# Two-branch gated attention layer with output projection, residual and layer norm

A Trainium2 kernel in Tile, and a series of changes to it. Each change is traced through the code, then its result is given.

The kernel splits activations and weights into a rounded part and a remainder (`xh`/`xl`, `wh`/`wl`). TensorE sums three products of these parts in PSUM, while SyncE loads `raw` tiles and ScalarE and VectorE do the splitting in `prefetch`. A skewed loop of eleven passes runs the attention: pass `i` makes the queries of pair `i`, the scores of pair `i - 1`, the normalisation and transposes of pair `i - 2`, and the product with `vv` of pair `i - 3`. The bias tile `toep` is gathered from a DRAM tile `rd`, and `kall` holds block-diagonal keys whose opposite halves are zero. Gated projections, the output product and a layer norm follow. Tile's tracked dependencies and the slot counts of each tag order the engines.

## The inputs

The reference program's inputs, by name, type and shape:

~~~text
x: float32 [1, 256, 1024]
w_in: float32 [1, 1024, 5376]
b_gate: float32 [1, 2048]
sinks: float32 [1, 8]
rel_table: float32 [32, 16]
w_out_a: float32 [1, 512, 1024]
w_out_b: float32 [1, 512, 1024]
w_out: float32 [1, 1024, 1024]
ln_gamma: float32 [1, 1024]
ln_beta: float32 [1, 1024]
~~~

## The kernel

This version passes the check below.

~~~python
import math
from contextlib import ExitStack
import numpy as np
import concourse.bass as bass
import concourse.tile as tile
from concourse import mybir
from concourse.masks import make_identity
from concourse._compat import with_exitstack
F32 = mybir.dt.float32
F32R = mybir.dt.float32r
BF16 = mybir.dt.bfloat16
AF = mybir.ActivationFunctionType
ALU = mybir.AluOpType
P = 128
S = 256
D = 1024
NK = D // P
HD = 64
NB = 32
WINDOW = 128
NEG = -1e30
BIG = 3.0e38
ALPHA = 2.0 ** 0.25
LN_EPS = 1e-5
SCALE = HD ** -0.5
RL = 384
RW = 8 * RL
KA, QA, KQB, ZA, ZB, GA, GB = 0, 1, 5, 13, 17, 21, 29
WARM = 10
RAWS = 5
LEAD = 6
@with_exitstack
def hybrid_layer(ctx: ExitStack, tc: tile.TileContext, xT, x2, w_t, w_v, w_a, w_b, w_o,
                 b_gate, sinks, table, onehot, gamma, beta, out):
    nc = tc.nc
    const = ctx.enter_context(tc.tile_pool(name="const", bufs=1))
    wp = ctx.enter_context(tc.tile_pool(name="wp", bufs=1))
    work = ctx.enter_context(tc.tile_pool(name="work", bufs=2))
    psum = ctx.enter_context(tc.tile_pool(name="psum", bufs=1, space=bass.MemoryType.PSUM))
    dram = ctx.enter_context(tc.tile_pool(name="dram", bufs=1, space=bass.MemoryType.DRAM))
    ctx.enter_context(tc.manual_schedule())
    banks = {"acc": 3, "sc": 2, "pt": 2, "o": 1}
    def bank(tag):
        return psum.tile([P, 512], F32, tag=tag, name=f"ps_{tag}", bufs=banks[tag])
    idle = const.tile([P, 512], BF16, name="idle")
    nc.vector.memset(idle, 0.0)
    warm = bank("o")
    for _ in range(WARM):
        nc.tensor.matmul(warm, idle[:, :P], idle, start=True, stop=True)
    tab = const.tile([NB + 1, 2 * P], F32, name="tab")
    oh = work.tile([NB + 1, 2, RL], F32, tag="res", name="oh")
    nc.gpsimd.memset(tab[NB:NB + 1, :], NEG)
    nc.gpsimd.dma_start(tab[:NB, :], table)
    nc.gpsimd.dma_start(oh, onehot)
    sink = const.tile([P, 8], F32, name="sink")
    nc.gpsimd.dma_start(sink, sinks)
    bg = const.tile([P, 16], F32, name="bg")
    nc.gpsimd.dma_start(bg, b_gate)
    ident = const.tile([P, P], F32, name="ident")
    make_identity(nc, ident)
    nsink = const.tile([P, 8], F32, name="nsink")
    nc.gpsimd.tensor_scalar_mul(nsink, sink, -1.0)
    eps = const.tile([P, 1], F32, name="eps")
    nc.gpsimd.memset(eps, LN_EPS)
    kall = const.tile([P, 3, 2, 2, S], F32R, tag="big12", name="kall")
    kbd = [(kall[:, i, 0], kall[:, i, 1]) for i in range(3)]
    nc.vector.memset(kall[:HD, :, :, 1, :].bitcast(F32), 0.0)
    nc.vector.memset(kall[HD:, :, :, 0, :].bitcast(F32), 0.0)
    xraw = const.tile([P, NK, S], F32, tag="x8", name="xraw")
    xh = const.tile([P, NK, S], F32R, name="xh")
    xl = const.tile([P, NK, S], F32R, name="xl")
    order = [("v", k) for k in range(NK)]
    order += [("t", t) for t in range(GA)]
    for g, w in ((GA, "a"), (GB, "b")):
        for c in range(8):
            order.append(("t", g + c))
            if c % 2 == 0:
                order.append((w, c // 2))
    order += [("o", k) for k in range(NK)]
    ready = {}
    cursor = 0
    def prefetch(upto):
        nonlocal cursor
        while cursor < min(upto, len(order)):
            kind, n = order[cursor]
            if kind == "v":
                nc.sync.dma_start(xraw[:, n, :], xT[:, n, :])
                nc.scalar.activation(xh[:, n, :], xraw[:, n, :], AF.Copy)
                nc.vector.tensor_sub(xl[:, n, :], xraw[:, n, :], xh[:, n, :].bitcast(F32))
            width = 640 if kind == "v" else 1024
            src = {"v": lambda: w_v[:, n, :], "t": lambda: w_t[n], "a": lambda: w_a[n], "b": lambda: w_b[n],
                   "o": lambda: w_o[n * P:(n + 1) * P, :]}[kind]()
            raw = wp.tile([P, 1024], F32, tag="raw", name="wraw", bufs=RAWS)
            nc.sync.dma_start(raw[:, :width], src)
            wh = wp.tile([P, 1024], F32R, tag="wh", name="wh", bufs=8)
            wl = wp.tile([P, 1024], F32R, tag="wl", name="wl", bufs=8)
            nc.scalar.activation(wh[:, :width], raw[:, :width], AF.Copy)
            nc.vector.tensor_sub(wl[:, :width], raw[:, :width], wh[:, :width].bitcast(F32))
            ready[kind, n] = wh, wl
            cursor += 1
    def weights(kind, n):
        prefetch(order.index((kind, n)) + 1 + LEAD)
        return ready[kind, n]
    def contract(acc, w, off, a, a0, n):
        (wh, wl), (ah, al) = w, a
        cols = [slice(off + k * P, off + (k + 1) * P) for k in range(n)]
        for k in range(n):
            nc.tensor.matmul(acc, wh[:, cols[k]], ah[:, a0 + k, :], start=(k == 0), stop=False)
            nc.tensor.matmul(acc, wh[:, cols[k]], al[:, a0 + k, :], start=False, stop=False)
        for k in range(n):
            nc.tensor.matmul(acc, wl[:, cols[k]], ah[:, a0 + k, :], start=False, stop=(k == n - 1))
    def project(t):
        w = weights("t", t)
        acc = bank("acc")[:, :S]
        contract(acc, w, 0, (xh, xl), 0, NK)
        return acc
    def keys(t, b):
        acc = project(t)
        h, l = kbd[b]
        for j in range(2):
            r = slice(j * HD, (j + 1) * HD)
            nc.scalar.activation(h[r, j, :], acc[r, :], AF.Copy)
            nc.vector.tensor_sub(l[r, j, :], acc[r, :], h[r, j, :].bitcast(F32))
    def queries(t):
        acc = project(t)
        qh = work.tile([P, S], F32R, name="qh")
        ql = work.tile([P, S], F32R, name="ql")
        nc.scalar.activation(qh, acc, AF.Copy, scale=SCALE)
        nc.vector.scalar_tensor_tensor(ql, acc, SCALE, qh.bitcast(F32), op0=ALU.mult, op1=ALU.subtract)
        return qh, ql
    def scores(q, b, heads, sinks_at):
        qh, ql = q
        kh, kl = kbd[b]
        pr = work.tile([P, 2, RL], F32, name="pr_", bufs=3)
        nm = work.tile([P, 4], F32, name="nm")
        sm = work.tile([P, 4], F32, name="sm")
        outs = []
        for blk in range(2):
            n = P * (blk + 1)
            o = bank("sc")[:, :2 * n].rearrange("p (j n) -> p j n", j=2)
            qs = slice(blk * P, (blk + 1) * P)
            nc.tensor.matmul(o, qh[:, qs], kh[:, :, :n], start=True, stop=False)
            nc.tensor.matmul(o, ql[:, qs], kh[:, :, :n], start=False, stop=False)
            nc.tensor.matmul(o, qh[:, qs], kl[:, :, :n], start=False, stop=True)
            for j in range(2):
                at = 2 * blk + j
                dst = pr[:, j, P * blk:P * blk + n]
                init = nsink[:, sinks_at + j:sinks_at + j + 1] if sinks_at is not None else BIG
                nc.vector.tensor_tensor_reduce(dst, o[:, j, :], toep[:, heads + j, S - n:], scale=-1.0, scalar=init,
                                               op0=ALU.add, op1=ALU.min, accum_out=nm[:, at:at + 1])
                nc.scalar.activation(dst, dst, AF.Exp, bias=nm[:, at:at + 1], scale=-1.0,
                                     accum_out=sm[:, at:at + 1])
                outs.append((dst, at))
        es = None
        if sinks_at is not None:
            es = work.tile([P, 4], F32, name="es")
            sk = sink[:, sinks_at:sinks_at + 2].unsqueeze(1).to_broadcast([P, 2, 2])
            nc.vector.tensor_tensor(es.rearrange("p (a b) -> p a b", a=2), nm.rearrange("p (a b) -> p a b", a=2), sk,
                                    op=ALU.add)
            nc.scalar.activation(es, es, AF.Exp)
        return pr, outs, sm, es
    def normalise(pr, outs, sm, es):
        if es is not None:
            nc.vector.tensor_add(sm, sm, es)
        rs = work.tile([P, 4], F32, name="rs")
        nc.vector.reciprocal(rs, sm)
        for dst, at in outs:
            nc.gpsimd.tensor_scalar_mul(dst, dst, rs[:, at:at + 1])
    def turn(pr):
        both = []
        for j in range(2):
            pt = bank("pt")
            for b in range(3):
                nc.tensor.transpose(pt[:, b * P:(b + 1) * P], pr[:, j, b * P:(b + 1) * P], ident)
            pts = work.tile([P, RL], F32, name="pts", bufs=4)
            if j == 0:
                nc.scalar.activation(pts, pt[:, :RL], AF.Copy)
            else:
                nc.vector.tensor_copy(pts, pt[:, :RL])
            both.append(pts)
        return both
    def attend(both, vcols, dst):
        o = bank("o")[:, :S]
        for part in range(2):
            for j, pts in enumerate(both):
                r = slice(j * HD, (j + 1) * HD)
                c = slice(vcols + j * HD, vcols + (j + 1) * HD)
                if part == 0:
                    nc.tensor.matmul(o[r, :], vv[:, 0, c], pts[:, :S], start=True, stop=False)
                else:
                    nc.tensor.matmul(o[r, P:], vv[:, 1, c], pts[:, S:], start=False, stop=True)
        nc.scalar.activation(dst, o, AF.Copy)
    rvec = work.tile([P, 2, RL], F32, tag="pr_", name="rvec", bufs=3)
    rd = dram.tile([2, 24 * RW], F32, name="rd")
    toep = const.tile([P, 16, S], F32, tag="big16", name="toep")
    for s in range(2):
        pr = bank("pt")
        nc.tensor.matmul(pr[:, :RL], tab[:, s * P:(s + 1) * P], oh[:, s, :], start=True, stop=True)
        nc.vector.tensor_copy(rvec[:, s, :], pr[:, :RL])
        nc.gpsimd.dma_start(rd[s, :16 * RW].rearrange("(p l) -> p l", p=P), rvec[:, s, :])
        nc.gpsimd.dma_start(rd[s, 16 * RW:].rearrange("(p l) -> p l", p=P // 2), rvec[:P // 2, s, :])
        for a in range(8):
            src = bass.AP(tensor=rd.tensor, offset=rd.offset + s * 24 * RW + a * (RW - 16) + 127,
                          ap=[[RW - 1, 16], [RL, 8], [1, S]])
            nc.gpsimd.dma_start(toep[16 * a:16 * a + 16, 8 * s:8 * s + 8, :], src)
    vv = const.tile([P, 2, 640], F32, name="vv")
    vacc = [[bank("acc")[:, :320] for _ in range(2)], [bank("sc")[:, :320] for _ in range(2)]]
    for k in range(NK):
        wh, wl = weights("v", k)
        for a, w, s0, s1 in ((xh, wh, k == 0, False), (xl, wh, False, False), (xh, wl, False, k == NK - 1)):
            for t in range(2):
                for c in range(2):
                    nc.tensor.matmul(vacc[t][c], a[:, k, t * P:(t + 1) * P], w[:, c * 320:(c + 1) * 320],
                                     start=s0, stop=s1)
    for t in range(2):
        for c in range(2):
            nc.scalar.activation(vv[:, t, c * 320:(c + 1) * 320], vacc[t][c], AF.Copy)
    yh = const.tile([P, 8, S], F32R, name="yh")
    yl = const.tile([P, 8, S], F32R, name="yl")
    ov = const.tile([P, 8, S], F32, tag="ov8", name="ov")
    def gate(i, acc):
        y = work.tile([P, S], F32, name="y")
        nc.scalar.activation(y, acc, AF.Silu)
        nc.vector.tensor_mul(y, ov[:, i, :], y)
        nc.scalar.activation(yh[:, i, :], y, AF.Copy)
        nc.vector.tensor_sub(yl[:, i, :], y, yh[:, i, :].bitcast(F32))
    queued, raised, turned = {}, {}, {}
    keys(KA, 0)
    for i in range(11):
        prefetch(order.index(("t", QA + i if i < 4 else KQB + 2 * (i - 4) if i < 8 else ZA + i - 8)) + 1 + LEAD)
        if 2 <= i < 10:
            normalise(*raised[i - 2])
        if 4 <= i < 8:
            keys(KQB + 2 * (i - 4), 1 + i % 2)
        if i >= 3:
            attend(turned[i - 3], 0 if i - 3 < 4 else P + (i - 7) * P, ov[:, i - 3, :])
        if i < 8:
            queued[i] = queries(QA + i if i < 4 else KQB + 2 * (i - 4) + 1)
        else:
            acc = project(ZA + i - 8)
        if 1 <= i < 9:
            n = i - 1
            raised[n] = scores(queued[n], 0 if n < 4 else 1 + n % 2, 2 * n, 2 * n if n < 4 else None)
        if 2 <= i < 10:
            turned[i - 2] = turn(raised[i - 2][0])
        if i >= 8:
            gate(i - 8, acc)
    for i in range(3, 8):
        gate(i, project(ZA + i))
    ga = const.tile([P, 8, S], F32, tag="big12", name="ga")
    mm = const.tile([P, 2, 8, S], F32R, tag="big16", name="mm")
    mh, ml = mm[:, 0], mm[:, 1]
    for br, (tiles, w_y) in enumerate(((GA, "a"), (GB, "b"))):
        for c in range(8):
            acc = project(tiles + c)
            sg = work.tile([P, S], F32, name="sg")
            at = 8 * br + c
            nc.scalar.activation(sg, acc, AF.Sigmoid, bias=bg[:, at:at + 1])
            w = weights(w_y, c // 2)
            acc = bank("acc")[:, :S]
            contract(acc, w, (c % 2) * 512, (yh, yl), 4 * br, 4)
            if br == 0:
                nc.vector.tensor_mul(ga[:, c, :], acc, sg)
            else:
                m = work.tile([P, S], F32, name="m")
                nc.vector.tensor_mul(m, acc, sg)
                nc.vector.tensor_add(m, m, ga[:, c, :])
                nc.scalar.activation(mh[:, c, :], m, AF.Copy)
                nc.vector.tensor_sub(ml[:, c, :], m, mh[:, c, :].bitcast(F32))
    xr = const.tile([P, 2, D], F32, tag="x8", name="xr")
    nc.sync.dma_start(xr, x2.rearrange("(t p) d -> p t d", p=P))
    gb = const.tile([P, 2, D], F32, tag="ov8", name="gb")
    nc.sync.dma_start(gb[:, 0, :], gamma.to_broadcast([P, D]))
    nc.sync.dma_start(gb[:, 1, :], beta.to_broadcast([P, D]))
    sd = work.tile([P, 1], F32, name="sd")
    nc.scalar.activation(sd, eps, AF.Sqrt)
    for t in range(2):
        ts = slice(t * P, (t + 1) * P)
        res = work.tile([P, D], F32, tag="res", name="res")
        st = work.tile([P, 4, 6], F32, name="st")
        def products(cuts):
            accs = [bank("acc" if t == 0 else "sc" if i < 2 else "pt")[:, :b - a] for i, (a, b) in enumerate(cuts)]
            for k in range(NK):
                wh, wl = weights("o", k)
                for a, w, s0, s1 in ((mh, wh, k == 0, False), (ml, wh, False, False), (mh, wl, False, k == NK - 1)):
                    for acc, (lo, hi) in zip(accs, cuts):
                        nc.tensor.matmul(acc, a[:, k, ts], w[:, lo:hi], start=s0, stop=s1)
            for acc, (lo, hi) in zip(accs, cuts):
                nc.vector.scalar_tensor_tensor(res[:, lo:hi], xr[:, t, lo:hi], ALPHA, acc, op0=ALU.mult, op1=ALU.add)
                for q in range(lo // S, hi // S):
                    nc.vector.bn_stats(st[:, q, :], res[:, q * S:(q + 1) * S])
        if t == 0:
            products([(0, 512), (512, 1024)])
        else:
            for cut in ((0, 512), (512, 768), (768, 1024)):
                products([cut])
        mv = work.tile([P, 2], F32, name="mv")
        nc.vector.bn_aggr(mv, st)
        sd = work.tile([P, 1], F32, name="sd")
        nc.scalar.activation(sd, mv[:, 1:2], AF.Sqrt, bias=eps)
        rstd = work.tile([P, 1], F32, name="rstd")
        nc.vector.reciprocal(rstd, sd)
        for lo, hi in ((0, 512), (512, 1024)):
            nc.vector.scalar_tensor_tensor(res[:, lo:hi], res[:, lo:hi], mv[:, 0:1], gb[:, 0, lo:hi],
                                           op0=ALU.subtract, op1=ALU.mult)
            nc.vector.scalar_tensor_tensor(res[:, lo:hi], res[:, lo:hi], rstd, gb[:, 1, lo:hi],
                                           op0=ALU.mult, op1=ALU.add)
            nc.sync.dma_start(out[ts, lo:hi], res[:, lo:hi])
def _bucket(n):
    n = np.maximum(n, 0)
    half = NB // 2
    nf = np.maximum(n, 1).astype(np.float32)
    large = half + (np.log(nf / half) / math.log(128 / half) * (NB - half)).astype(np.int32)
    return np.where(n < half, n, np.minimum(large, NB - 1))
def _onehot():
    u = np.arange(RL)
    dist = 255 - u
    oh = np.zeros((NB + 1, 2, RL), np.float32)
    for s, far in ((0, WINDOW), (1, S)):
        ok = (dist >= 0) & (dist < far)
        row = np.where(ok, _bucket(dist), NB)
        oh[row, s, u] = 1.0
    return oh
def kernel(x, w_in, b_gate, sinks, rel_table, w_out_a, w_out_b, w_out, ln_gamma, ln_beta):
    import concourse.bacc as _bacc
    from concourse.bass_utils import run_bass_kernel_spmd as _run
    arr = np.ascontiguousarray
    x = np.asarray(x)[0]
    w = np.asarray(w_in)[0]
    ends = np.cumsum([512, 128, 128, 512, 512, 512, 512, 512, 1024, 1024])
    qa, ka, va, za, qb, kb, vb, zb, g1, g2 = np.split(w, ends[:-1], axis=1)
    perm = np.concatenate([np.r_[i * HD:(i + 1) * HD, (i + 4) * HD:(i + 5) * HD] for i in range(4)])
    hperm = np.array([h for i in range(4) for h in (i, i + 4)])
    col = lambda a, i: a[:, i * P:(i + 1) * P]
    qa, za = qa[:, perm], za[:, perm]
    tiles = [ka] + [col(qa, i) for i in range(4)]
    for i in range(4):
        tiles += [col(kb, i), col(qb, i)]
    tiles += [col(a, i) for a in (za, zb) for i in range(4)]
    tiles += [col(a, i) for a in (g1, g2) for i in range(8)]
    w_t = arr(np.stack([t.reshape(NK, P, P).transpose(1, 0, 2).reshape(P, NK * P) for t in tiles]))
    w_v = arr(np.concatenate([va, vb], axis=1).reshape(NK, P, 640).transpose(1, 0, 2))
    def out_tiles(a):
        return arr(a.reshape(4, P, 4, 2, P).transpose(2, 1, 3, 0, 4).reshape(4, P, 1024))
    table = np.asarray(rel_table)
    table = arr(np.concatenate([np.tile(table[:, hperm], 16), np.tile(table[:, 8:], 16)], axis=1))
    named = {
        "xT": arr(x.T.reshape(NK, P, S).transpose(1, 0, 2)),
        "x2": arr(x),
        "w_t": w_t,
        "w_v": w_v,
        "w_a": out_tiles(np.asarray(w_out_a)[0][perm]),
        "w_b": out_tiles(np.asarray(w_out_b)[0]),
        "w_o": arr(np.asarray(w_out)[0]),
        "b_gate": arr(np.asarray(b_gate)[0].reshape(16, P).T),
        "sinks": arr(np.broadcast_to(np.asarray(sinks)[0][hperm], (P, 8))),
        "table": table,
        "onehot": _onehot(),
        "gamma": arr(np.asarray(ln_gamma)),
        "beta": arr(np.asarray(ln_beta)),
    }
    nc = _bacc.Bacc("TRN2", target_bir_lowering=False, num_devices=1)
    arrays, args = {}, []
    for name, a in named.items():
        arrays[f"in_{name}"] = a
        args.append(nc.dram_tensor(f"in_{name}", a.shape, mybir.dt.from_np(a.dtype), kind="ExternalInput").ap())
    o = nc.dram_tensor("out_0", (S, D), F32, kind="ExternalOutput").ap()
    with tile.TileContext(nc) as tc:
        hybrid_layer(tc, *args, o)
    r = _run(nc, [arrays], core_ids=[0])
    return r.results[0]["out_0"].reshape(1, S, D)
~~~

## The check

Each version is built for the chip and then run in the instruction-level simulator with its race detector on. The run must end, and the outputs must be finite and agree with the reference within bounds. A version can fail by a data race (a PSUM bank conflict among them), a semaphore race, a deadlock, NaN or inf, wrong values, a read of memory that it has not written, or a refusal by the build. The simulator fills memory that was never written with NaN and refuses most reads of bytes that still belong to an earlier tile. Tile gives a tile its slot at its first write; tiles of one tag take their slots in the order in which the code first writes them, while other ready work may be reordered; a deadlock over slots is found when the kernel is built.

## Change 1, to the kernel above

~~~diff
--- before.py
+++ after.py
@@ -212,6 +212,20 @@
                 for c in range(2):
                     nc.tensor.matmul(vacc[t][c], a[:, k, t * P:(t + 1) * P], w[:, c * 320:(c + 1) * 320],
                                      start=s0, stop=s1)
+        if k == 2:
+            rvec = work.tile([P, 2, RL], F32, tag="pr_", name="rvec", bufs=3)
+            rd = dram.tile([2, 24 * RW], F32, name="rd")
+            toep = const.tile([P, 16, S], F32, tag="big16", name="toep")
+            for s in range(2):
+                pr = bank("pt")
+                nc.tensor.matmul(pr[:, :RL], tab[:, s * P:(s + 1) * P], oh[:, s, :], start=True, stop=True)
+                nc.vector.tensor_copy(rvec[:, s, :], pr[:, :RL])
+                nc.gpsimd.dma_start(rd[s, :16 * RW].rearrange("(p l) -> p l", p=P), rvec[:, s, :])
+                nc.gpsimd.dma_start(rd[s, 16 * RW:].rearrange("(p l) -> p l", p=P // 2), rvec[:P // 2, s, :])
+                for a in range(8):
+                    src = bass.AP(tensor=rd.tensor, offset=rd.offset + s * 24 * RW + a * (RW - 16) + 127,
+                                  ap=[[RW - 1, 16], [RL, 8], [1, S]])
+                    nc.gpsimd.dma_start(toep[16 * a:16 * a + 16, 8 * s:8 * s + 8, :], src)
     for t in range(2):
         for c in range(2):
             nc.scalar.activation(vv[:, t, c * 320:(c + 1) * 320], vacc[t][c], AF.Copy)
~~~

The change builds `rvec`, `rd` and `toep` again inside the value-projection loop at `k == 2`, and keeps the earlier build. Two things are to be checked: whether the second `toep` can take its single slot once all accesses to the first one are done, and whether the `bank("pt")` matmuls leave the open `vacc` accumulations in the `acc` and `sc` banks untouched.

The first `rd` is touched by four writes (two per `s`) and sixteen gathers, and the first `toep` only by those sixteen gathers. They wait on the first `rvec` copies and the first `pt` matmuls, all earlier in the code, and on nothing in the second build. `scores` looks `toep` up when it is called, after the loop, so it reads the second tile and the first has no reader. The single slot of `toep` comes free once the first gathers finish. The second `rvec` takes another of the three `pr_` slots, and the second `rd` is written whole: 16 and 8 times `RW` per `s`, before its gathers read it.

`banks` gives `acc` 3, `sc` 2, `pt` 2 and `o` 1, eight separate 2 KiB banks. The four `vacc` groups sit one per bank, two in `acc` and two in `sc`. The Trainium skill's page "PSUM — Partial Sum Buffer" says that a first matmul clears written bits only in its own output's bank. The `start=True` matmuls in `pt` thus leave the `vacc` bits set, and `k` from 3 to 7 keeps accumulating.

Verdict: it passes the check.

Result: the version passed the check.

## Change 2, on top of change 1

~~~diff
--- before.py
+++ after.py
@@ -27,7 +27,7 @@
 RW = 8 * RL
 KA, QA, KQB, ZA, ZB, GA, GB = 0, 1, 5, 13, 17, 21, 29
 WARM = 10
-RAWS = 5
+RAWS = 3
 LEAD = 6
 @with_exitstack
 def hybrid_layer(ctx: ExitStack, tc: tile.TileContext, xT, x2, w_t, w_v, w_a, w_b, w_o,
@@ -190,19 +190,6 @@
                 else:
                     nc.tensor.matmul(o[r, P:], vv[:, 1, c], pts[:, S:], start=False, stop=True)
         nc.scalar.activation(dst, o, AF.Copy)
-    rvec = work.tile([P, 2, RL], F32, tag="pr_", name="rvec", bufs=3)
-    rd = dram.tile([2, 24 * RW], F32, name="rd")
-    toep = const.tile([P, 16, S], F32, tag="big16", name="toep")
-    for s in range(2):
-        pr = bank("pt")
-        nc.tensor.matmul(pr[:, :RL], tab[:, s * P:(s + 1) * P], oh[:, s, :], start=True, stop=True)
-        nc.vector.tensor_copy(rvec[:, s, :], pr[:, :RL])
-        nc.gpsimd.dma_start(rd[s, :16 * RW].rearrange("(p l) -> p l", p=P), rvec[:, s, :])
-        nc.gpsimd.dma_start(rd[s, 16 * RW:].rearrange("(p l) -> p l", p=P // 2), rvec[:P // 2, s, :])
-        for a in range(8):
-            src = bass.AP(tensor=rd.tensor, offset=rd.offset + s * 24 * RW + a * (RW - 16) + 127,
-                          ap=[[RW - 1, 16], [RL, 8], [1, S]])
-            nc.gpsimd.dma_start(toep[16 * a:16 * a + 16, 8 * s:8 * s + 8, :], src)
     vv = const.tile([P, 2, 640], F32, name="vv")
     vacc = [[bank("acc")[:, :320] for _ in range(2)], [bank("sc")[:, :320] for _ in range(2)]]
     for k in range(NK):
@@ -241,9 +228,6 @@
     queued, raised, turned = {}, {}, {}
     keys(KA, 0)
     for i in range(11):
-        prefetch(order.index(("t", QA + i if i < 4 else KQB + 2 * (i - 4) if i < 8 else ZA + i - 8)) + 1 + LEAD)
-        if 2 <= i < 10:
-            normalise(*raised[i - 2])
         if 4 <= i < 8:
             keys(KQB + 2 * (i - 4), 1 + i % 2)
         if i >= 3:
@@ -252,6 +236,8 @@
             queued[i] = queries(QA + i if i < 4 else KQB + 2 * (i - 4) + 1)
         else:
             acc = project(ZA + i - 8)
+        if 2 <= i < 10:
+            normalise(*raised[i - 2])
         if 1 <= i < 9:
             n = i - 1
             raised[n] = scores(queued[n], 0 if n < 4 else 1 + n % 2, 2 * n, 2 * n if n < 4 else None)
@@ -261,7 +247,7 @@
             gate(i - 8, acc)
     for i in range(3, 8):
         gate(i, project(ZA + i))
-    ga = const.tile([P, 8, S], F32, tag="big12", name="ga")
+    ga = const.tile([P, 8, S], F32, name="ga")
     mm = const.tile([P, 2, 8, S], F32R, tag="big16", name="mm")
     mh, ml = mm[:, 0], mm[:, 1]
     for br, (tiles, w_y) in enumerate(((GA, "a"), (GB, "b"))):
~~~

The change drops the first `toep` build and the loop's explicit `prefetch`, sets `RAWS` to 3, moves `normalise` after the projection and gives `ga` its own slot. Two things are to be checked: whether `weights` alone has every `wh` and `wl` written before its matmuls without a slot deadlock, and whether `normalise` still scales each `pr` between its `scores` and its `turn`.

`weights` calls `prefetch(order.index((kind, n)) + 1 + LEAD)` before returning, so a call for entry p has written entries through p + 6. With eight `wh` and `wl` slots, entry p + 6 finds a free slot once entry p - 2 and all entries before it are done. `keys(KA, 0)`, the loop and its tail use `t` entries 0 to 20 in ascending order. An `a` or `b` entry p is used again after `t` entry p + 1, and that use still comes before p + 8 is written, in the call for p + 2. The eight `o` entries fill eight slots. With three `raw` slots, a load waits for the cast and subtract three entries earlier. Every slot wait points back in the code, so no circle forms.

`scores` makes `raised[i - 2]` in pass `i - 1`; pass `i` runs `normalise` on it once, then `turn`. `sm` has two slots, and the next `scores` takes the one already normalised in pass `i - 1`. The remaining `toep` is built at `k == 2`, before any `scores`.

With `ga` separate, `const` takes 91.66 KiB, `wp` 76 and `work` 33.63: 201.3 of about 208 KiB usable.

Verdict: it passes the check.

Result: the version passed the check.

## Change 3, to the kernel above

~~~diff
--- before.py
+++ after.py
@@ -247,7 +247,7 @@
             gate(i - 8, acc)
     for i in range(3, 8):
         gate(i, project(ZA + i))
-    ga = const.tile([P, 8, S], F32, tag="big12", name="ga")
+    ga = const.tile([P, 8, S], F32, name="ga")
     mm = const.tile([P, 2, 8, S], F32R, tag="big16", name="mm")
     mh, ml = mm[:, 0], mm[:, 1]
     for br, (tiles, w_y) in enumerate(((GA, "a"), (GB, "b"))):
~~~

The change removes the tag `big12` from `ga`, so that `ga` takes a slot of its own instead of the one `kall` used. Two things are to be checked: whether all pools, with 8 KiB more per partition and `RAWS` at 5, fit in the usable SBUF, and whether `mm` still takes the `big16` slot only after the last read of `toep`.

Per partition, `const` held 83.66 KiB: 2.66 for `idle`, `tab`, `ident` and the small tiles, 12 for `big12`, 8 each for `x8`, `xh`, `xl`, `yh`, `yl` and `ov8`, 16 for `big16` and 5 for `vv`. An untagged `ga` adds 8 × 256 × 4 bytes, while `kall` keeps `big12` at 12 KiB, which gives 91.66. `wp` takes 4 KiB times 5 + 8 + 8 slots, 84 KiB. Together they hold 175.66 KiB.

`work` needs 8 KiB for `res`, 9 for `pr_`, 6 for `pts`, 2 each for `qh`, `ql`, `y`, `sg` and `m`, and 0.63 for the small tiles: 33.63. The sum is 209.3 KiB. The Trainium skill's page "SBUF — State Buffer" gives about 208 KiB usable on trn2. `const` and `wp` are opened before `work`, so `work` is the pool left short.

`toep` is last read by `scores` for pair 7 in pass 8, and `mm` is first written in the second gated branch, so the `big16` hand-over is ordered. That does not help: the pools cannot be placed.

Verdict: the build refuses it.

Result: the version was refused by the build.

~~~text
ValueError: Not enough space for pool "work" with 33.625 kb per partition, max_allocated=0 in MemoryType.SB. There was 32.1875 kb per partition left
  Pool allocated at kernel.py:38
  line 369, in kernel: hybrid_layer(tc, *args, o)
~~~

## Change 4, to the kernel above

~~~diff
--- before.py
+++ after.py
@@ -50,8 +50,8 @@
     tab = const.tile([NB + 1, 2 * P], F32, name="tab")
     oh = work.tile([NB + 1, 2, RL], F32, tag="res", name="oh")
     nc.gpsimd.memset(tab[NB:NB + 1, :], NEG)
-    nc.gpsimd.dma_start(tab[:NB, :], table)
-    nc.gpsimd.dma_start(oh, onehot)
+    nc.scalar.dma_start(tab[:NB, :], table)
+    nc.scalar.dma_start(oh, onehot)
     sink = const.tile([P, 8], F32, name="sink")
     nc.gpsimd.dma_start(sink, sinks)
     bg = const.tile([P, 16], F32, name="bg")
@@ -64,8 +64,6 @@
     nc.gpsimd.memset(eps, LN_EPS)
     kall = const.tile([P, 3, 2, 2, S], F32R, tag="big12", name="kall")
     kbd = [(kall[:, i, 0], kall[:, i, 1]) for i in range(3)]
-    nc.vector.memset(kall[:HD, :, :, 1, :].bitcast(F32), 0.0)
-    nc.vector.memset(kall[HD:, :, :, 0, :].bitcast(F32), 0.0)
     xraw = const.tile([P, NK, S], F32, tag="x8", name="xraw")
     xh = const.tile([P, NK, S], F32R, name="xh")
     xl = const.tile([P, NK, S], F32R, name="xl")
~~~

The change issues the `tab` and `oh` loads from the scalar queue and removes the two VectorE memsets of `kall`. Two things are to be checked: whether every element of `kh` and `kl` that the `scores` matmuls read has been written, with zeros opposite each head, and whether the `tab` and `oh` loads and the `NEG` memset complete before the matmul that reads them.

`keys` writes `h[r, j, :]` and `l[r, j, :]` with `r` covering partitions 0 to 63 for `j` 0 and 64 to 127 for `j` 1. That is half of each [128, 2, 256] part. The other two blocks, `kall[:HD, :, :, 1, :]` and `kall[HD:, :, :, 0, :]`, were written only by the removed memsets, and `kall` is the first tile in `big12`. In pass 1, `scores` for pair 0 and block 0 issues `nc.tensor.matmul(o, qh[:, qs], kh[:, :, :n], start=True, stop=False)` with `n` = 128 on `kbd[0]`. It contracts over all 128 partitions for both `j`, so 64 unwritten partitions enter each head's columns. On a chip, too, whatever lies there would be multiplied by the other head's queries and added to the scores.

The `tab` load writes partitions 0 to 31 and the `NEG` memset partition 32, so they do not overlap. Both loads are plain copies, and the matmul on `tab` and `oh` waits for their completion and for the memset. That place holds; the read of the unwritten half of `kall` decides.

Verdict: it reads memory that it has not written, or goes out of bounds.

Result: the version read memory that it had not written, or went out of bounds.

~~~text
RuntimeError: Attempt to read data for sbuf tensor kall_102 (id: 14) accessed memory that's partially uninitialized
~~~

## Change 5, on top of change 2

~~~diff
--- before.py
+++ after.py
@@ -62,10 +62,15 @@
     nc.gpsimd.tensor_scalar_mul(nsink, sink, -1.0)
     eps = const.tile([P, 1], F32, name="eps")
     nc.gpsimd.memset(eps, LN_EPS)
-    kall = const.tile([P, 3, 2, 2, S], F32R, tag="big12", name="kall")
-    kbd = [(kall[:, i, 0], kall[:, i, 1]) for i in range(3)]
-    nc.vector.memset(kall[:HD, :, :, 1, :].bitcast(F32), 0.0)
-    nc.vector.memset(kall[HD:, :, :, 0, :].bitcast(F32), 0.0)
+    kbd = []
+    for i in range(3):
+        pair = []
+        for part in "hl":
+            t = const.tile([P, 2, S], F32R, name=f"kbd{i}{part}")
+            nc.gpsimd.memset(t[:HD, 1, :].bitcast(F32), 0.0)
+            nc.gpsimd.memset(t[HD:, 0, :].bitcast(F32), 0.0)
+            pair.append(t)
+        kbd.append(pair)
     xraw = const.tile([P, NK, S], F32, tag="x8", name="xraw")
     xh = const.tile([P, NK, S], F32R, name="xh")
     xl = const.tile([P, NK, S], F32R, name="xl")
@@ -247,7 +252,7 @@
             gate(i - 8, acc)
     for i in range(3, 8):
         gate(i, project(ZA + i))
-    ga = const.tile([P, 8, S], F32, name="ga")
+    ga = const.tile([P, 8, S], F32, tag="big12", name="ga")
     mm = const.tile([P, 2, 8, S], F32R, tag="big16", name="mm")
     mh, ml = mm[:, 0], mm[:, 1]
     for br, (tiles, w_y) in enumerate(((GA, "a"), (GB, "b"))):
~~~

The change replaces `kall` with six separate `const` tiles in `kbd`, zeroes their unused halves on GpSimd, and puts `ga` under the tag `big12`. Two things are to be checked: whether the six tiles made through `t` hold distinct slots with both halves written before `scores` reads them, and whether `ga` in `big12` fits SBUF beside them without displacing a live tile.

The six tiles are named `kbd0h` to `kbd2l` and carry no tag, so the name is the tag, just as `name="pr_"` in `scores` is what `tag="pr_"` on `rvec` refers to (under two tags the starting version would need 210.3 KiB). Six tags with `bufs=1` give six slots of 2 KiB. In each, GpSimd zeroes `t[:HD, 1, :]` and `t[HD:, 0, :]`, while `keys` fills partitions 0 to 63 at `j` 0 and 64 to 127 at `j` 1. `keys(KA, 0)` runs before the loop, and `kbd[1 + i % 2]` is filled in pass `i`, one pass before `scores` reads it. Every element of `kh[:, :, :n]` and `kl[:, :, :n]` is thus written first, and Tile makes the matmul wait for both writers.

With `kall` gone, `ga` is the only tile tagged `big12`, so its first write in the first gated branch waits for no earlier tile and displaces none. The slot is 8 KiB. `const` sums to 91.66 KiB (12 for the keys, 8 for `ga`, 71.66 for the rest), `wp` with `RAWS = 3` to 4 × (3 + 8 + 8) = 76, and `work` to 33.63. The total is 201.3, below the 208 KiB or so that the Trainium skill's page "SBUF — State Buffer" calls usable.

Verdict: it passes the check.

Result: the version passed the check.
